# Encoder block of two gated FFNs, a mixing stage and cross-attention

A Trainium2 kernel in raw Bass, and a series of changes to it. Each change is traced through the code, then its result is given.

SyncE streams every weight matrix but `spatial_w` as units of two 128-row tiles by 512 columns into the four slots of `raw`; ScalarE copies each unit into `w_hi`, VectorE subtracts to get `w_lo`, and TensorE multiplies both parts and accumulates in `acc`. Activations are transposed by TensorE into `tp` or `aux`, and ScalarE and VectorE split most of them again into high and low parts, many scaled by columns of `gains`. GpSimd builds the constants, raises mean squares to the power -0.5, applies the affine step and the causal masks, and loads `mem`. Order between engines comes from counting semaphores: `w_loaded`, `w_hi_done`, `w_lo_done` and `w_used` carry the weight ring, and the lists `FILLS`, `AUX`, `STATS`, `SQUARES` and `RESIDUAL` number hand-overs that other semaphores count. At the end ScalarE scales token half 0 of `h`, VectorE scales half 1, and SyncE stores the columns.

## The inputs

The reference program's inputs, by name, type and shape:

~~~text
x: float32 [1, 256, 2048]
mem: float32 [1, 256, 2048]
ffn1_norm: float32 [1, 2048]
ffn1_w_in: float32 [1, 2048, 11264]
ffn1_w_out: float32 [1, 5632, 2048]
mix_norm: float32 [1, 2048]
w_mix_in: float32 [1, 2048, 5120]
ln_v_gain: float32 [1, 1024]
ln_v_bias: float32 [1, 1024]
spatial_w: float32 [1, 8, 128, 128]
spatial_b: float32 [1, 8, 128]
gnorm_a: float32 [1, 1024]
gnorm_b: float32 [1, 1024]
w_mix_out: float32 [1, 2048, 2048]
cross_norm: float32 [1, 2048]
mem_norm: float32 [1, 2048]
w_cq: float32 [1, 2048, 2048]
w_ckv: float32 [1, 2048, 4096]
w_co: float32 [1, 2048, 2048]
ffn2_norm: float32 [1, 2048]
ffn2_w_in: float32 [1, 2048, 11264]
ffn2_w_out: float32 [1, 5632, 2048]
final_norm: float32 [2048]
~~~

## The kernel

This version passes the check below. Parts that the changes do not touch are left out, as marked.

~~~python
from contextlib import ExitStack
import concourse.bass as bass
from concourse import mybir
from concourse.alu_op_type import AluOpType as ALU
P = 128
D = 2048
TOK = 256
FF = 5632
W_GROUP = 1024
HEADS_B = 8
EPS = 1e-6
CH = 512
NT = TOK // P
UK = 2
RING = 4
DC = D // CH
KT = D // P
U8 = KT // UK
FKT = FF // P
U22 = FKT // UK
FJ = FF // CH
FFN1_IN = 0
FFN1_OUT = FFN1_IN + 2 * FJ * U8
MIX_IN = FFN1_OUT + DC * U22
CKV = MIX_IN + 10 * U8
MIX_OUT = CKV + 2 * DC * U8
CQ = MIX_OUT + DC * U8
CO = CQ + DC * U8
FFN2_IN = CO + DC * U8
FFN2_OUT = FFN2_IN + 2 * FJ * U8
UNITS = FFN2_OUT + DC * U22
MIX_COLS = [1024, 1536, 0, 512, 2048, 3072, 2560, 3584, 4096, 4608]
CKV_COLS = [D + CH * c for c in range(DC)] + [CH * c for c in range(DC)]
FILLS = [("x", DC), ("hid1", FJ), ("h1", DC), ("ws", 1), ("mem", DC), ("qk", 4), ("ya0", 1), ("ya1", 1),
         ("ck0", 1), ("yb0", 1), ("ck1", 1), ("yb1", 1), ("ck2", 1), ("ck3", 1),
         ("h2", DC), ("cq", DC), ("h3", DC), ("hid2", FJ)]
PLAIN_FILLS = ("ws", "qk", "ck0", "ck1", "ck2", "ck3", "cq")
AUX = ["gain_x", "gains", "sgu0", "sgu1"]
for _j in range(4):
    AUX += [f"z{_j}", f"cum{_j}", f"av{_j}"]
AUX += ["s0", "pt0", "o0", "s1", "pt1", "o1", "s2", "pt2", "o2", "s3", "pt3", "o3"]
STATS = ["x", "h1", "ln0", "ln1", "mem", "ya", "yb", "h2", "h3", "out"]
SQUARES = [("x", DC), ("h1", DC), ("mem", DC), ("ya", 2), ("yb", 2), ("h2", DC), ("h3", DC), ("out", DC)]
GAIN_ROWS = [("ffn1_norm", 16), ("mix_norm", 16), ("gnorm_a", 8), ("gnorm_b", 8), ("cross_norm", 16),
             ("mem_norm", 16), ("ffn2_norm", 16), ("spatial_b", 8)]
GAIN_AT = {}
for _name, _rows in GAIN_ROWS:
    GAIN_AT[_name] = sum(r for _, r in GAIN_ROWS[:len(GAIN_AT)])
N_GAINS = sum(r for _, r in GAIN_ROWS)
STAGED = [("qk", 4), ("ck", DC), ("cq", DC)]
RESIDUAL = [("x", 1), ("h1", DC), ("h2", DC), ("h3", DC), ("out", DC)]
VALUES = [("bv", 2), ("cv", DC)]
def number(order, name, k=0):
    n = 0
    for other, count in order:
        if other == name:
            return n + k
        n += count
    raise KeyError(name)
def split_number(name, k=0):
    return number([f for f in FILLS if f[0] not in PLAIN_FILLS], name, k)
Y_FILLS = ["ya0", "ya1", "yb0", "yb1"]
Y_GAINS = [GAIN_AT["gnorm_a"], GAIN_AT["gnorm_a"] + 4, GAIN_AT["gnorm_b"], GAIN_AT["gnorm_b"] + 4]
CO_PAIR = ([(0, u) for u in range(U8 - 2)] + [(1, u) for u in range(U8 - 2)]
           + [(0, U8 - 2), (0, U8 - 1), (1, U8 - 2), (1, U8 - 1)])
def ring_distance(u, after_long):
    if u >= RING or not after_long:
        return RING
    return U22 % RING if u < U22 % RING else U22 % RING + RING
# ... lines 70 to 76 left out
def encoder_block(nc, x, mem, ffn1_norm, ffn1_w_in, ffn1_w_out, mix_norm, w_mix_in, ln_v_gain,
# ... lines 78 to 81 left out
    ACT = mybir.ActivationFunctionType
    AX = mybir.AxisListType.X
# ... lines 84 to 87 left out
    with ctx:
        def sb(name, shape, dt=f32, scope=ctx):
            return scope.enter_context(nc.sbuf_tensor(name, shape, dt))
        def sem(name):
            return ctx.enter_context(nc.semaphore(name))
# ... lines 93 to 136 left out
        acc = ctx.enter_context(nc.psum_tensor("acc", [P, 2 * NT, CH], f32))
        tp = ctx.enter_context(nc.psum_tensor("tp", [P, 4, TOK], f32))
        aux = ctx.enter_context(nc.psum_tensor("aux", [P, 2, CH], f32))
# ... lines 140 to 142 left out
        w_lo_done = sem("w_lo_done")
        w_used = sem("w_used")
        t_full = sem("t_full")
        t_hi = sem("t_hi")
        t_read = sem("t_read")
        aux_full = sem("aux_full")
        aux_read = sem("aux_read")
        o_hi = sem("o_hi")
        x_in = [sem(f"x_in{q}") for q in range(DC)]
        gain_x_in = sem("gain_x_in")
        gains_in = sem("gains_in")
        ln_in = sem("ln_in")
        ws_in = sem("ws_in")
        mem_in = sem("mem_in")
        fin_in = sem("fin_in")
        consts = sem("consts")
        silu_done = sem("silu_done")
        hid_done = sem("hid_done")
        staged = sem("staged")
# ... lines 162 to 175 left out
        sp_masked = sem("sp_masked")
        ex_done = sem("ex_done")
        exp_done = sem("exp_done")
        ex_masked = sem("ex_masked")
        yb_done = sem("yb_done")
        cq_done = sem("cq_done")
        nmax_done = sem("nmax_done")
        prob_exp = sem("prob_exp")
        prob_done = sem("prob_done")
        last_done = sem("last_done")
        out_act = sem("out_act")
        out_dve = sem("out_dve")
        out_stored = sem("out_stored")
        act_self = sem("act_self")
        dve_self = sem("dve_self")
        pool_self = sem("pool_self")
        block = ctx.enter_context(nc.Block())
        def stat(name):
            return STATS.index(name)
        def rate(u, length):
            return len(range(u % RING, length, RING))
        @block.sync
        def _(eng):
            def load(w, row, col, first, u, after_long=False, wait=True):
                if wait:
                    eng.wait_ge(w_lo_done, first + (u - ring_distance(u, after_long) + 1))
                src = w[row * UK * P:(row + 1) * UK * P, bass.ds(col, CH)]
                eng.dma_start(raw[:, u % RING], src.rearrange("(k p) n -> p k n", p=P)
                              ).then_inc(w_loaded[u % RING], 16)
            def chunk(w, col, first, after_long=False):
                for u in range(U8):
                    load(w, u, col, first, u, after_long)
            def ffn_in(w, base):
                for u in range(U8):
                    if base == FFN1_IN and u < DC:
                        eng.dma_start(h[:, :, u * CH:(u + 1) * CH],
                                      x[0, :, u * CH:(u + 1) * CH].rearrange("(t p) n -> p t n", p=P)
                                      ).then_inc(x_in[u], 16)
                    load(w, u, 0, base, u, wait=base != FFN1_IN or u >= RING)
                chunk(w, FF, base + U8)
                with eng.Fori(1, FJ) as j:
                    chunk(w, CH * j, base + 2 * U8 * j)
                    chunk(w, CH * j + FF, base + 2 * U8 * j + U8)
            def ffn_out(w, base):
                for u in range(U22):
                    load(w, u, 0, base, u)
                with eng.Fori(1, DC) as n:
                    for u in range(U22):
                        load(w, u, CH * n, base + U22 * n, u, after_long=True)
            ffn_in(ffn1_w_in[0], FFN1_IN)
            ffn_out(ffn1_w_out[0], FFN1_OUT)
            for c, col in enumerate(MIX_COLS):
                chunk(w_mix_in[0], col, MIX_IN + U8 * c, after_long=c == 0)
            for c, col in enumerate(CKV_COLS):
                chunk(w_ckv[0], col, CKV + U8 * c)
            for c in range(DC):
                chunk(w_mix_out[0], CH * c, MIX_OUT + U8 * c)
            for c in range(DC):
                chunk(w_cq[0], CH * c, CQ + U8 * c)
            for pos, (c, u) in enumerate(CO_PAIR):
                load(w_co[0], u, CH * c, CO, pos)
            for c in range(2, DC):
                chunk(w_co[0], CH * c, CO + U8 * c)
            ffn_in(ffn2_w_in[0], FFN2_IN)
            ffn_out(ffn2_w_out[0], FFN2_OUT)
            for n in range(DC):
                for t, done in ((1, out_dve), (0, out_act)):
                    eng.wait_ge(done, n + 1)
                    eng.dma_start(out[0, t * P:(t + 1) * P, n * CH:(n + 1) * CH],
                                  h[:, t, n * CH:(n + 1) * CH]).then_inc(out_stored, 16)
            eng.wait_ge(out_stored, 16 * DC * NT)
        @block.gpsimd
        def _(eng):
            steps = [0]
            def chain(ins):
                steps[0] += 1
                ins.then_inc(pool_self, 1)
                eng.wait_ge(pool_self, steps[0])
            chain(eng.memset(ident[:], 0.0))
            eng.affine_select(out=ident[:], in_=ident[:], compare_op=ALU.not_equal, fill=1.0, base=0,
                              pattern=[[-1, P]], channel_multiplier=1).then_inc(consts, 1)
            chain(eng.memset(ones[:], 1.0))
            eng.affine_select(out=tri[:], in_=ones[:], compare_op=ALU.is_ge, fill=0.0, base=0,
                              pattern=[[-1, P]], channel_multiplier=1).then_inc(consts, 1)
            chain(eng.memset(minus_half[:], -0.5))
            def rstd_of(name, n):
                k = stat(name)
                eng.wait_ge(stat_in, k + 1)
                eng.tensor_tensor(rstd[:, k, 0:n], tot[:, k, 0:n], minus_half[:, 0:n], ALU.pow
                                  ).then_inc(stat_out, 1)
            def affine(half):
                cols = slice(half * CH, (half + 1) * CH)
                v = uv[:, :, W_GROUP + half * CH:W_GROUP + (half + 1) * CH]
                eng.wait_ge(v_norm, half + 1)
                if half == 0:
                    eng.wait_ge(ln_in, 32)
                for t in range(NT):
                    last = eng.tensor_tensor(v[:, t], v[:, t], row_gain[:, 0, cols], ALU.mult)
                chain(last)
                for t in range(NT):
                    last = eng.tensor_tensor(v[:, t], v[:, t], row_gain[:, 1, cols], ALU.add)
                last.then_inc(v_affine, 1)
            def load_mem(q):
                if q:
                    eng.wait_ge(t_full, number(FILLS, "mem", q - 1) + 1)
                    eng.wait_ge(sq_done, number(SQUARES, "mem", q - 1) + 1)
                eng.dma_start(memq[:], mem[0, :, q * CH:(q + 1) * CH].rearrange("(t p) n -> p t n", p=P)
                              ).then_inc(mem_in, 16)
            rstd_of("x", NT)
            eng.dma_start(row_gain[:, 0], ln_v_gain[0:1, :].broadcast_to([P, W_GROUP])
                          ).then_inc(ln_in, 16)
            eng.dma_start(row_gain[:, 1], ln_v_bias[0:1, :].broadcast_to([P, W_GROUP])
                          ).then_inc(ln_in, 16)
            load_mem(0)
            eng.wait_ge(t_read, number(FILLS, "h1", 2) + 1)
            eng.dma_start(stage[:].rearrange("p t (g s) -> p (t g) s", s=P),
                          spatial_w[0].rearrange("g t s -> t g s")).then_inc(ws_in, 16)
            rstd_of("h1", NT)
            rstd_of("ln0", 8)
            load_mem(1)
            affine(0)
            rstd_of("ln1", 8)
            load_mem(2)
            affine(1)
            load_mem(3)
            eng.wait_ge(v_affine, 2)
            eng.dma_start(row_gain[:].rearrange("p a n -> p (a n)"),
                          final_norm.rearrange("(a n) -> a n", a=1).broadcast_to([P, D])
                          ).then_inc(fin_in, 16)
            rstd_of("mem", NT)
            rstd_of("ya", NT)
            for j in range(4):
                for src, ready, done in ((sp, sp_done, sp_masked), (ex, exp_done, ex_masked)):
                    eng.wait_ge(ready, j + 1)
                    for lo in (0, 2 * P):
                        blk = src[:, :, lo:lo + P]
                        last = eng.affine_select(out=blk, in_=blk, compare_op=ALU.is_gt, fill=0.0,
                                                 base=0, pattern=[[0, 2], [1, P]],
                                                 channel_multiplier=-1)
                    last.then_inc(done, 1)
            rstd_of("yb", NT)
            rstd_of("h2", NT)
# ... lines 318 to 320 left out
        def _(eng):
            steps = [0]
            def chain(ins):
                steps[0] += 1
                ins.then_inc(act_self, 1)
                eng.wait_ge(act_self, steps[0])
            def split(base, n, u, length=U8, after_long=False, wait=True):
                loads = slot_loads(base, u % RING) + u // RING + rate(u, length) * n
                eng.wait_ge(w_loaded[u % RING], 16 * loads + 16)
                if wait:
                    eng.wait_ge(w_used, base + length * n + (u - ring_distance(u, after_long) + 1))
                eng.activation(w_hi[:, u % RING], raw[:, u % RING], ACT.Copy).then_inc(w_hi_done, 1)
            def fill_hi(fill, dst, gain=None, src=tp):
                eng.wait_ge(t_full, fill + 1)
                if gain is None:
                    eng.activation(dst, src[:], ACT.Copy).then_inc(t_hi, 1)
                    return
                for i in range(4):
                    last = eng.activation(dst[:, i], src[:, i], ACT.Copy,
                                          scale=gains[:, bass.ds(gain + i, 1)])
                last.then_inc(t_hi, 1)
# ... lines 342 to 348 left out
            def residual_squares(name, n):
                eng.wait_ge(res_done, number(RESIDUAL, name) + n + 1)
                squares(name, n, h[:, :, bass.ds(CH * n, CH)])
# ... lines 352 to 358 left out
            def ffn_in(base, rs, gate_first, hid, first_hi):
                def gate(j, hid_dst):
                    for u in range(U8):
                        split(base, 2 * j, u)
                        if u == 6:
                            fill_hi(number(FILLS, hid) - 1 + j, hid_dst)
                def up(j):
                    for u in range(U8):
                        split(base, 2 * j + 1, u)
                        if u == 3:
                            eng.wait_ge(stat_out, stat(rs) + 1)
                            eng.wait_ge(w_used, base + U8 + 2 * U8 * j)
                            for t in range(NT):
                                last = eng.activation(stage[:, t], acc[:, t], ACT.Silu,
                                                      scale=rstd[:, stat(rs), t:t + 1])
                            last.then_inc(silu_done, 1)
                gate_first()
                up(0)
                with eng.Fori(1, DC + 1) as j:
                    gate(j, first_hi[:, bass.ds(4 * j - 4, 4), :])
                    up(j)
                with eng.Fori(DC + 1, FJ) as j:
                    gate(j, hid_hi[:, bass.ds(4 * j - 4 - KT, 4), :])
                    up(j)
            def ffn_out(base, hid, name, h_hi, gain):
                for u in range(U22):
                    split(base, 0, u, U22)
                    if u == 6:
                        fill_hi(number(FILLS, hid, FJ - 1), hid_hi[:, FKT - KT - 4:FKT - KT])
                with eng.Fori(1, DC) as n:
                    for u in range(U22):
                        split(base, n, u, U22, after_long=True)
                        if u == 4:
                            eng.wait_ge(res_done, number(RESIDUAL, name) + n)
                            squares(name, n - 1, stage[:])
                        if u == 6 and h_hi is not None:
                            fill_hi(number(FILLS, name) - 1 + n,
                                    h_hi[:, bass.ds(4 * n - 4, 4), :], gain - 4 + 4 * n)
            def load_gains(names, done):
                for name, rows in names:
                    g = gain_dram[name]
                    src = g[0] if name == "spatial_b" else g[0].rearrange("(r p) -> r p", p=P)
                    eng.dma_start(gains_raw[GAIN_AT[name]:GAIN_AT[name] + rows, :], src
                                  ).then_inc(done, 16)
            load_gains(GAIN_ROWS[:1], gain_x_in)
            eng.wait_ge(consts, 2)
            eng.activation(nmax[:, 0:1], ones[:, 0:1], ACT.Copy).then_inc(act_self, 1)
            steps[0] += 1
            def first_gate_of_x():
                eng.wait_ge(aux_read, AUX.index("gain_x") + 1)
                at = {0: [0], 2: [1], 4: [2], 5: [3]}
                for u in range(U8):
                    if u == 4:
                        load_gains(GAIN_ROWS[1:], gains_in)
                    for q in at.get(u, []):
                        fill_hi(number(FILLS, "x", q), a_hi[:, 4 * q:4 * q + 4],
                                GAIN_AT["ffn1_norm"] + 4 * q, src=(tp, aux4)[q % 2])
                    split(FFN1_IN, 0, u, wait=u >= RING)
                    if u >= RING:
                        squares("x", u - RING, h[:, :, (u - RING) * CH:(u - RING + 1) * CH])
            ffn_in(FFN1_IN, "x", first_gate_of_x, "hid1", b_hi)
            ffn_out(FFN1_OUT, "hid1", "h1", a_hi, GAIN_AT["mix_norm"])
            for c in range(10):
                first = MIX_IN + U8 * c
                for u in range(U8):
# ... lines 424 to 433 left out
                    if u == 3 and 1 <= c <= 4:
                        if c == 1:
                            eng.wait_ge(stat_out, stat("h1") + 1)
                        eng.wait_ge(w_used, first)
                        col = MIX_COLS[c - 1]
                        for t in range(NT):
# ... lines 440 to 495 left out
            def head_out_hi(head):
                eng.wait_ge(aux_full, AUX.index(f"o{head}") + 1)
                eng.activation(a_hi[:, 4 * head:4 * head + 4], aux4, ACT.Copy).then_inc(o_hi, 1)
# ... lines 499 to 540 left out
            def first_gate_of_h3():
                for u in range(U8):
                    split(FFN2_IN, 0, u)
                    if u == 4:
                        residual_squares("h3", DC - 1)
                    if u == 6:
                        fill_hi(number(FILLS, "h3", 3), b_hi[:, 12:16], GAIN_AT["ffn2_norm"] + 12)
            ffn_in(FFN2_IN, "h3", first_gate_of_h3, "hid2", a_hi)
            ffn_out(FFN2_OUT, "hid2", "out", None, None)
            eng.wait_ge(res_done, number(RESIDUAL, "out", DC - 1) + 1)
            eng.wait_ge(sq_done, number(SQUARES, "out", DC - 1))
            eng.activation(junk[:, 0], h[:, 0, D - CH:D], ACT.Square,
                           accum_out=sq[:, stat("out"), 0, DC - 1:DC]).then_inc(sq_done, 1)
            eng.wait_ge(stat_out, stat("out") + 1)
            for n in range(DC):
                if n == DC - 1:
                    eng.wait_ge(last_done, 2)
                src = stage[:, 0] if n == DC - 1 else h[:, 0, n * CH:(n + 1) * CH]
                eng.activation(h[:, 0, n * CH:(n + 1) * CH], src, ACT.Copy,
                               scale=rstd[:, stat("out"), 0:1]).then_inc(out_act, 1)
        @block.vector
        def _(eng):
            steps = [0]
            def chain(ins):
                steps[0] += 1
                ins.then_inc(dve_self, 1)
                eng.wait_ge(dve_self, steps[0])
            def split(u, count):
                eng.wait_ge(w_hi_done, count + 1)
                eng.tensor_tensor(w_lo[:, u % RING], raw[:, u % RING], w_hi[:, u % RING].bitcast(f32),
                                  ALU.subtract).then_inc(w_lo_done, 1)
            def fill_lo(split_fill, dst, hi, gain=None, src=tp):
                eng.wait_ge(t_hi, split_fill + 1)
                if gain is None:
                    eng.tensor_tensor(dst, src[:], hi.bitcast(f32), ALU.subtract).then_inc(t_read, 1)
                    return
                for i in range(4):
                    last = eng.scalar_tensor_tensor(
                        out=dst[:, i], in0=src[:, i], scalar=gains[:, bass.ds(gain + i, 1)],
                        in1=hi[:, i].bitcast(f32), op0=ALU.mult, op1=ALU.subtract)
                last.then_inc(t_read, 1)
            def fill_copy(fill, dst, scale=1.0):
                eng.wait_ge(t_full, fill + 1)
                eng.tensor_scalar(dst, tp[:], scale, None, ALU.mult).then_inc(t_read, 1)
            def residual(done, acc_at, n, scale=1.0):
                eng.wait_ge(w_used, done)
                cols = h[:, :, bass.ds(CH * n, CH)]
                eng.scalar_tensor_tensor(out=cols, in0=acc[:, bass.ds(NT * acc_at, NT), :], scalar=scale,
                                         in1=cols, op0=ALU.mult, op1=ALU.add).then_inc(res_done, 1)
            def mean_square(name, quarters, width):
                eng.wait_ge(sq_done, number(SQUARES, name, quarters - 1) + 1)
                k = stat(name)
                chain(eng.tensor_reduce(out=tot[:, k, 0:NT], in_=sq[:, k, :, 0:quarters], axis=AX,
                                        op=ALU.add))
                eng.tensor_scalar(tot[:, k, 0:NT], tot[:, k, 0:NT], 1.0 / width, EPS, ALU.mult, ALU.add
                                  ).then_inc(stat_in, 1)
            def values(done, acc_at, rs, dst):
                eng.wait_ge(w_used, done)
                for t in range(NT):
                    last = eng.tensor_scalar(dst[:, t], acc[:, NT * acc_at + t],
                                             rstd[:, stat(rs), t:t + 1], None, ALU.mult)
                last.then_inc(val_done, 1)
            def ffn_in(base, rs, gate_first, hid, first_hi, first_lo):
                def hidden(j):
                    eng.wait_ge(silu_done, silus[base] + 1 + j)
                    eng.wait_ge(w_used, base + 2 * U8 + 2 * U8 * j)
                    for t in range(NT):
                        last = eng.scalar_tensor_tensor(
                            out=stage[:, t], in0=acc[:, NT + t], scalar=rstd[:, stat(rs), t:t + 1],
                            in1=stage[:, t], op0=ALU.mult, op1=ALU.mult)
                    last.then_inc(hid_done, 1)
                def gate(j, hi, lo):
                    for u in range(U8):
                        split(u, base + 2 * U8 * j + u)
                        if u == 3:
                            hidden(j - 1)
                        if u == 6:
                            fill_lo(split_number(hid) - 1 + j, lo, hi)
                def up(j):
                    for u in range(U8):
                        split(u, base + 2 * U8 * j + U8 + u)
                        if u == 0 and isinstance(j, int) and rs == "x":
                            mean_square("x", DC, D)
                        if u == 4 and isinstance(j, int) and rs == "x":
                            eng.wait_ge(aux_full, AUX.index("gains") + 1)
                            eng.tensor_copy(gains[:, GAIN_ROWS[0][1]:], aux[:, 0, GAIN_ROWS[0][1]:N_GAINS]
                                            ).then_inc(aux_read, 1)
                gate_first()
                up(0)
                with eng.Fori(1, DC + 1) as j:
                    gate(j, first_hi[:, bass.ds(4 * j - 4, 4), :], first_lo[:, bass.ds(4 * j - 4, 4), :])
                    up(j)
                with eng.Fori(DC + 1, FJ) as j:
                    gate(j, hid_hi[:, bass.ds(4 * j - 4 - KT, 4), :],
                         hid_lo[:, bass.ds(4 * j - 4 - KT, 4), :])
                    up(j)
                return hidden
            silus = {FFN1_IN: 0, FFN2_IN: FJ}
            def ffn_out(base, hidden, hid, name, hi, lo, gain):
                for u in range(U22):
                    split(u, base + u)
                    if u == 3:
                        hidden(FJ - 1)
                    if u == 6:
                        fill_lo(split_number(hid, FJ - 1), hid_lo[:, FKT - KT - 4:FKT - KT],
                                hid_hi[:, FKT - KT - 4:FKT - KT])
                if name == "out":
                    eng.wait_ge(fin_in, 16)
                with eng.Fori(1, DC) as n:
                    for u in range(U22):
                        split(u, base + U22 * n + u)
                        if u == 3:
                            eng.wait_ge(w_used, base + U22 * n)
                            eng.scalar_tensor_tensor(
                                out=stage[:], in0=acc[:, bass.ds(NT * ((n - 1) % 2), NT), :], scalar=0.5,
                                in1=h[:, :, bass.ds(CH * n - CH, CH)], op0=ALU.mult, op1=ALU.add
                                ).then_inc(res_done, 1)
                        if u == 5:
                            eng.wait_ge(res_done, number(RESIDUAL, name) + n)
                            cols = h[:, :, bass.ds(CH * n - CH, CH)]
                            if hi is not None:
                                eng.tensor_scalar(cols, stage[:], 1.0, None, ALU.mult)
                            for t in range(NT if hi is None else 0):
                                eng.tensor_tensor(cols[:, t:t + 1], stage[:, t:t + 1],
                                                  final_gain[:, :, bass.ds(CH * n - CH, CH)], ALU.mult)
                        if u == 6 and hi is not None:
                            fill_lo(split_number(name) - 1 + n, lo[:, bass.ds(4 * n - 4, 4), :],
                                    hi[:, bass.ds(4 * n - 4, 4), :], gain - 4 + 4 * n)
            eng.wait_ge(aux_full, AUX.index("gain_x") + 1)
            eng.tensor_copy(gains[:, 0:GAIN_ROWS[0][1]], aux[:, 0, 0:GAIN_ROWS[0][1]]
                            ).then_inc(aux_read, 1)
            eng.sem_inc(res_done, 1)
            def first_gate_of_x():
                at = {0: [0], 2: [1], 4: [2], 5: [3]}
                for u in range(U8):
                    for q in at.get(u, []):
                        fill_lo(split_number("x", q), a_lo[:, 4 * q:4 * q + 4],
                                a_hi[:, 4 * q:4 * q + 4], GAIN_AT["ffn1_norm"] + 4 * q,
                                src=(tp, aux4)[q % 2])
                    split(u, u)
# ... lines 681 to 820 left out
            def row_maxima(head):
                eng.wait_ge(aux_full, AUX.index(f"s{head}") + 1)
                chain(eng.tensor_reduce(out=nmax[:], in_=aux4[:, 0:NT], axis=AX, op=ALU.max))
                eng.tensor_scalar(nmax[:], nmax[:], -1.0, None, ALU.mult).then_inc(nmax_done, 1)
# ... lines 825 to 832 left out
            def copy_prob_t(head):
                eng.wait_ge(aux_full, AUX.index(f"pt{head}") + 1)
                eng.tensor_copy(prob_t[:], aux4[:, 2:4]).then_inc(aux_read, 1)
            def head_out_lo(head):
                eng.wait_ge(o_hi, head + 1)
                g = 4 * head
                eng.tensor_tensor(a_lo[:, g:g + 4], aux4, a_hi[:, g:g + 4].bitcast(f32), ALU.subtract
                                  ).then_inc(aux_read, 1)
            def copy_q_t(head):
                eng.wait_ge(t_full, number(FILLS, "cq", head) + 1)
                chain(eng.tensor_scalar(cq_t[:], tp[:], float(CH) ** -0.5, None, ALU.mult))
                eng.sem_inc(cq_done, 1)
                eng.sem_inc(t_read, 1)
# ... lines 846 to 892 left out
                    split(u, FFN2_IN + u)
                    if u == 3:
                        residual(FFN2_IN, 1, DC - 1)
                    if u == 6:
                        fill_lo(split_number("h3", 3), b_lo[:, 12:16], b_hi[:, 12:16],
                                GAIN_AT["ffn2_norm"] + 12)
                        mean_square("h3", DC, D)
            hidden = ffn_in(FFN2_IN, "h3", first_gate_of_h3, "hid2", a_hi, a_lo)
            ffn_out(FFN2_OUT, hidden, "hid2", "out", None, None, None)
            eng.wait_ge(w_used, UNITS)
            for t, done in ((0, res_done), (1, last_done)):
                c = h[:, t, D - CH:D]
                eng.scalar_tensor_tensor(out=c, in0=acc[:, NT + t], scalar=0.5, in1=c, op0=ALU.mult,
                                         op1=ALU.add).then_inc(done, 1)
            eng.wait_ge(last_done, 1)
            chain(eng.tensor_tensor_reduce(out=junk[:, 1], in0=c, in1=c, scale=1.0, scalar=0.0,
                                           op0=ALU.mult, op1=ALU.add,
                                           accum_out=sq[:, stat("out"), 1, DC - 1:DC]))
            mean_square("out", DC, D)
            eng.wait_ge(res_done, number(RESIDUAL, "out", DC - 1) + 1)
            for t in range(NT):
                last = eng.tensor_tensor(stage[:, t], h[:, t, D - CH:D], final_gain[:, 0, D - CH:D],
                                         ALU.mult)
            last.then_inc(last_done, 1)
            eng.wait_ge(last_done, 2)
            eng.wait_ge(stat_out, stat("out") + 1)
            for n in range(DC):
                src = stage[:, 1] if n == DC - 1 else h[:, 1, n * CH:(n + 1) * CH]
                eng.tensor_scalar(h[:, 1, n * CH:(n + 1) * CH], src, rstd[:, stat("out"), 1:2], None,
                                  ALU.mult).then_inc(out_dve, 1)
        @block.tensor
        def _(eng):
            def products(unit, slot, k_of, acc_at, start, stop):
                eng.wait_ge(w_lo_done, unit + 1)
                for i in range(UK):
                    x_hi, x_lo = k_of(i)
                    for t in range(NT):
# ... lines 930 to 934 left out
                        last = eng.matmul(dst, x_lo[:, rows], w_hi[:, slot, i], start=False,
                                          stop=stop and i == UK - 1)
                last.then_inc(w_used, 1)
            def unit_d(first, u, hi, lo, acc_at):
                products(first + u, u % RING,
                         lambda i: (hi[:, UK * u + i], lo[:, UK * u + i]), acc_at, u == 0, u == U8 - 1)
            def fill(srcs, dst=tp):
                for k in range(4):
                    for t in range(NT):
                        last = eng.transpose(dst[:, k, t * P:(t + 1) * P], srcs(k, t), ident[:])
                last.then_inc(t_full, 1)
            def from_stage(k, t):
                return stage[:, t, k * P:(k + 1) * P]
            def ffn_in(base, hi, lo, gate_first, hid):
                def up(j):
                    if not isinstance(j, int):
                        eng.wait_ge(hid_done, silus[base] + j)
                    for u in range(U8):
                        unit_d(base + 2 * U8 * j + U8, u, hi, lo, 1)
                gate_first()
                up(0)
                with eng.Fori(1, FJ) as j:
                    eng.wait_ge(silu_done, silus[base] + j)
                    for u in range(U8):
                        unit_d(base + 2 * U8 * j, u, hi, lo, 0)
                        if u == 2:
                            eng.wait_ge(hid_done, silus[base] + j)
                            eng.wait_ge(t_read, number(FILLS, hid) - 1 + j)
                            fill(from_stage)
                    up(j)
            silus = {FFN1_IN: 0, FFN2_IN: FJ}
            def ffn_out(base, in_base, hi, lo, hid, name, transposed):
                def k_tile(k):
                    return (hi[:, k], lo[:, k]) if k < KT else (hid_hi[:, k - KT], hid_lo[:, k - KT])
                def unit(n, u, acc_at):
                    products(base + U22 * n + u, u % RING, lambda i: k_tile(UK * u + i), acc_at,
                             u == 0, u == U22 - 1)
                eng.wait_ge(silu_done, silus[in_base] + FJ)
                for u in range(U22):
                    if u == U22 - 2:
                        eng.wait_ge(t_read, number(FILLS, hid, FJ - 1) + 1)
                    unit(0, u, 0)
                    if u == 2:
                        eng.wait_ge(hid_done, silus[in_base] + FJ)
                        eng.wait_ge(t_read, number(FILLS, hid, FJ - 1))
                        fill(from_stage)
                with eng.Fori(1, DC) as n:
                    eng.wait_ge(res_done, number(RESIDUAL, name) - 1 + n)
                    for u in range(U22):
                        unit(n, u, n % 2)
                        if u == 2 and transposed:
                            eng.wait_ge(res_done, number(RESIDUAL, name) + n)
                            eng.wait_ge(t_read, number(FILLS, name) - 1 + n)
                            fill(from_stage)
            def fill_h(name, res, n):
                eng.wait_ge(res_done, number(RESIDUAL, res, n) + 1)
                eng.wait_ge(t_read, number(FILLS, name, n))
                fill(lambda k, t: h[:, t, CH * n + k * P:CH * n + (k + 1) * P])
            def fill_stage(name, k, count):
                eng.wait_ge(staged, count)
                eng.wait_ge(t_read, number(FILLS, name, k))
                fill(from_stage)
            eng.wait_ge(consts, 2)
            for _ in range(6):
                eng.matmul(acc[:, 2 * NT - 1, 0:P], ones[:], ones[:], start=True, stop=True)
            eng.wait_ge(gain_x_in, 16)
            rows = GAIN_ROWS[0][1]
            eng.transpose(aux[:, 0, 0:rows], gains_raw[0:rows, :], ident[0:rows, 0:rows]
                          ).then_inc(aux_full, 1)
            def fill_x(q):
                eng.wait_ge(x_in[q], 16)
                if q == 1:
                    eng.wait_ge(aux_read, AUX.index("gain_x") + 1)
                if q >= 2:
                    eng.wait_ge(t_read, number(FILLS, "x", q - 2) + 1)
                fill(lambda k, t: h[:, t, CH * q + k * P:CH * q + (k + 1) * P], (tp, aux4)[q % 2])
            def first_gate_of_x():
                fill_x(0)
                fill_x(1)
                for u in range(U8):
                    if u in (2, 3):
                        fill_x(u)
                    if u % 2 == 0:
                        eng.wait_ge(t_read, number(FILLS, "x", u // 2) + 1)
                    unit_d(FFN1_IN, u, a_hi, a_lo, 0)
                eng.wait_ge(gains_in, 16 * len(GAIN_ROWS[1:]))
                eng.wait_ge(t_read, number(FILLS, "x", 3) + 1)
                eng.transpose(aux[:, 0, 0:N_GAINS], gains_raw[0:N_GAINS, :], ident[0:N_GAINS, 0:N_GAINS]
                              ).then_inc(aux_full, 1)
            ffn_in(FFN1_IN, a_hi, a_lo, first_gate_of_x, "hid1")
            ffn_out(FFN1_OUT, FFN1_IN, b_hi, b_lo, "hid1", "h1", True)
            for c in range(10):
                first = MIX_IN + U8 * c
                if c == 0:
                    eng.wait_ge(res_done, number(RESIDUAL, "h1", 2) + 1)
                if c == 1:
                    eng.wait_ge(res_done, number(RESIDUAL, "h1", 3) + 1)
                if 2 <= c <= 5:
                    eng.wait_ge(gelu_done, c - 1)
                if 6 <= c:
                    eng.wait_ge(staged, number(STAGED, "qk", c - 6) + 1)
                for u in range(U8):
                    if c == 0 and u % 2 == 0:
                        eng.wait_ge(t_read, number(FILLS, "h1", u // 2) + 1)
                    unit_d(first, u, a_hi, a_lo, c % 2)
                    if u == 1 and 4 <= c <= 5:
                        half = c - 4
                        eng.wait_ge(v_affine, half + 1)
                        eng.wait_ge(aux_read, AUX.index(f"sgu{half}"))
                        if half == 0:
                            eng.wait_ge(ws_done, 1)
                            eng.wait_ge(t_read, number(FILLS, "x", 3) + 1)
                        for g in range(4):
                            at = W_GROUP + (4 * half + g) * P
# ... lines 1049 to 1061 left out
                    if u == 4 and 1 <= c <= 4:
                        eng.wait_ge(mem_in, 16 * c)
                        eng.wait_ge(t_read, number(FILLS, "mem", c - 1))
                        fill(lambda k, t: memq[:, t, k * P:(k + 1) * P])
            for c in range(2 * DC):
# ... lines 1067 to 1071 left out
                for u in range(U8):
                    if c == 0 and u % 2 == 0:
                        eng.wait_ge(t_read, number(FILLS, "mem", u // 2) + 1)
                    unit_d(first, u, b_hi, b_lo, c % 2)
                    if u == 1 and c < 4:
                        if c % 2 == 0:
                            eng.wait_ge(t_read, number(FILLS, "qk", 3) + 1)
                        eng.wait_ge(aux_read, AUX.index(f"z{c}"))
                        for a in range(2):
                            q_t, k_t = qk_t[:, 2 * c + a], qk_t[:, HEADS_B + 2 * c + a]
                            eng.matmul(aux[:, a, 0:TOK], k_t[:, 0:P], q_t, start=True, stop=True)
                            last = eng.matmul(aux[:, a, TOK:384], k_t[:, P:TOK], q_t[:, P:TOK],
                                              start=True, stop=True)
                        last.then_inc(aux_full, 1)
                    if u == 5 and c < 4:
                        eng.wait_ge(sp_masked, c + 1)
                        eng.wait_ge(aux_read, AUX.index(f"cum{c}"))
                        for a in range(2):
                            eng.matmul(aux[:, a, 0:TOK], tri[:], sp[:, a, 0:TOK], start=True, stop=False)
                            eng.matmul(aux[:, a, P:TOK], ones[:], sp[:, a, TOK:384], start=False,
                                       stop=True)
                            last = eng.matmul(aux[:, a, TOK:384], tri[:], sp[:, a, TOK:384], start=True,
                                              stop=True)
                        last.then_inc(aux_full, 1)
                    if u == 7 and c < 4:
                        eng.wait_ge(ex_masked, c + 1)
                        eng.wait_ge(val_done, number(VALUES, "bv", 1) + 1)
                        eng.wait_ge(aux_read, AUX.index(f"av{c}"))
                        mixed = aux[:, 0].rearrange("p (a t d) -> p a t d", a=2, t=NT)
                        for a in range(2):
# ... lines 1102 to 1106 left out
                            last = eng.matmul(mixed[:, a, 1], ex[:, a, TOK:384], vb[:, 1, head],
                                              start=False, stop=True)
                        last.then_inc(aux_full, 1)
                    if (c, u) in ((0, 2), (0, 5)):
                        k0 = 0 if u == 2 else 4
                        eng.wait_ge(ya_done, 3)
                        eng.wait_ge(t_read, number(FILLS, Y_FILLS[k0 // 4]))
                        fill(lambda k, t: uv[:, t, (k0 + k) * P:(k0 + k + 1) * P])
                    if (c, u) in ((5, 5), (6, 5)):
# ... lines 1116 to 1213 left out
INPUTS = ["x", "mem", "ffn1_norm", "ffn1_w_in", "ffn1_w_out", "mix_norm", "w_mix_in", "ln_v_gain",
          "ln_v_bias", "spatial_w", "spatial_b", "gnorm_a", "gnorm_b", "w_mix_out", "cross_norm",
          "mem_norm", "w_cq", "w_ckv", "w_co", "ffn2_norm", "ffn2_w_in", "ffn2_w_out", "final_norm"]
def kernel(**inputs):
# ... lines 1218 to 1222 left out
    for name in INPUTS:
        a = np.ascontiguousarray(inputs[name])
        arrays["in_" + name] = a
        args.append(nc.dram_tensor("in_" + name, a.shape, mybir.dt.from_np(a.dtype),
                                   kind="ExternalInput").ap())
    out = nc.dram_tensor("out_h", (1, TOK, D), mybir.dt.float32, kind="ExternalOutput").ap()
# ... lines 1229 to 1232 left out
~~~

## The check

Each version is built for the chip and then run in the instruction-level simulator with its race detector on. The run must end, and the outputs must be finite and agree with the reference within bounds. A version can fail by a data race (a PSUM bank conflict among them), a semaphore race, a deadlock, NaN or inf, wrong values, a read of memory that it has not written, or a refusal by the build. The simulator fills memory that was never written with NaN and refuses most reads of bytes that still belong to an earlier tile.

## Change 1, to the kernel above

~~~diff
--- before.py
+++ after.py
@@ -35,7 +35,7 @@
          ("ck0", 1), ("yb0", 1), ("ck1", 1), ("yb1", 1), ("ck2", 1), ("ck3", 1),
          ("h2", DC), ("cq", DC), ("h3", DC), ("hid2", FJ)]
 PLAIN_FILLS = ("ws", "qk", "ck0", "ck1", "ck2", "ck3", "cq")
-AUX = ["gain_x", "gains", "sgu0", "sgu1"]
+AUX = ["gains", "sgu0", "sgu1"]
 for _j in range(4):
     AUX += [f"z{_j}", f"cum{_j}", f"av{_j}"]
 AUX += ["s0", "pt0", "o0", "s1", "pt1", "o1", "s2", "pt2", "o2", "s3", "pt3", "o3"]
@@ -239,11 +239,11 @@
             ffn_in(ffn2_w_in[0], FFN2_IN)
             ffn_out(ffn2_w_out[0], FFN2_OUT)
             for n in range(DC):
-                for t, done in ((1, out_dve), (0, out_act)):
-                    eng.wait_ge(done, n + 1)
-                    eng.dma_start(out[0, t * P:(t + 1) * P, n * CH:(n + 1) * CH],
-                                  h[:, t, n * CH:(n + 1) * CH]).then_inc(out_stored, 16)
-            eng.wait_ge(out_stored, 16 * DC * NT)
+                eng.wait_ge(out_act, n + 1)
+                eng.wait_ge(out_dve, n + 1)
+                eng.dma_start(out[0, :, n * CH:(n + 1) * CH].rearrange("(t p) n -> p t n", p=P),
+                              h[:, :, n * CH:(n + 1) * CH]).then_inc(out_stored, 16)
+            eng.wait_ge(out_stored, 16 * DC)
         @block.gpsimd
         def _(eng):
             steps = [0]
@@ -292,11 +292,11 @@
                           spatial_w[0].rearrange("g t s -> t g s")).then_inc(ws_in, 16)
             rstd_of("h1", NT)
             rstd_of("ln0", 8)
+            affine(0)
             load_mem(1)
-            affine(0)
             rstd_of("ln1", 8)
+            affine(1)
             load_mem(2)
-            affine(1)
             load_mem(3)
             eng.wait_ge(v_affine, 2)
             eng.dma_start(row_gain[:].rearrange("p a n -> p (a n)"),
@@ -394,22 +394,15 @@
                         if u == 6 and h_hi is not None:
                             fill_hi(number(FILLS, name) - 1 + n,
                                     h_hi[:, bass.ds(4 * n - 4, 4), :], gain - 4 + 4 * n)
-            def load_gains(names, done):
-                for name, rows in names:
-                    g = gain_dram[name]
-                    src = g[0] if name == "spatial_b" else g[0].rearrange("(r p) -> r p", p=P)
-                    eng.dma_start(gains_raw[GAIN_AT[name]:GAIN_AT[name] + rows, :], src
-                                  ).then_inc(done, 16)
-            load_gains(GAIN_ROWS[:1], gain_x_in)
-            eng.wait_ge(consts, 2)
-            eng.activation(nmax[:, 0:1], ones[:, 0:1], ACT.Copy).then_inc(act_self, 1)
-            steps[0] += 1
+            for name, rows in GAIN_ROWS:
+                g = gain_dram[name]
+                src = g[0] if name == "spatial_b" else g[0].rearrange("(r p) -> r p", p=P)
+                eng.dma_start(gains_raw[GAIN_AT[name]:GAIN_AT[name] + rows, :], src
+                              ).then_inc(gains_in, 16)
             def first_gate_of_x():
-                eng.wait_ge(aux_read, AUX.index("gain_x") + 1)
+                eng.wait_ge(aux_read, AUX.index("gains") + 1)
                 at = {0: [0], 2: [1], 4: [2], 5: [3]}
                 for u in range(U8):
-                    if u == 4:
-                        load_gains(GAIN_ROWS[1:], gains_in)
                     for q in at.get(u, []):
                         fill_hi(number(FILLS, "x", q), a_hi[:, 4 * q:4 * q + 4],
                                 GAIN_AT["ffn1_norm"] + 4 * q, src=(tp, aux4)[q % 2])
@@ -666,9 +659,8 @@
                         if u == 6 and hi is not None:
                             fill_lo(split_number(name) - 1 + n, lo[:, bass.ds(4 * n - 4, 4), :],
                                     hi[:, bass.ds(4 * n - 4, 4), :], gain - 4 + 4 * n)
-            eng.wait_ge(aux_full, AUX.index("gain_x") + 1)
-            eng.tensor_copy(gains[:, 0:GAIN_ROWS[0][1]], aux[:, 0, 0:GAIN_ROWS[0][1]]
-                            ).then_inc(aux_read, 1)
+            eng.wait_ge(aux_full, AUX.index("gains") + 1)
+            eng.tensor_copy(gains[:], aux[:, 0, 0:N_GAINS]).then_inc(aux_read, 1)
             eng.sem_inc(res_done, 1)
             def first_gate_of_x():
                 at = {0: [0], 2: [1], 4: [2], 5: [3]}
@@ -899,22 +891,12 @@
                         mean_square("h3", DC, D)
             hidden = ffn_in(FFN2_IN, "h3", first_gate_of_h3, "hid2", a_hi, a_lo)
             ffn_out(FFN2_OUT, hidden, "hid2", "out", None, None, None)
-            eng.wait_ge(w_used, UNITS)
-            for t, done in ((0, res_done), (1, last_done)):
-                c = h[:, t, D - CH:D]
-                eng.scalar_tensor_tensor(out=c, in0=acc[:, NT + t], scalar=0.5, in1=c, op0=ALU.mult,
-                                         op1=ALU.add).then_inc(done, 1)
-            eng.wait_ge(last_done, 1)
-            chain(eng.tensor_tensor_reduce(out=junk[:, 1], in0=c, in1=c, scale=1.0, scalar=0.0,
-                                           op0=ALU.mult, op1=ALU.add,
-                                           accum_out=sq[:, stat("out"), 1, DC - 1:DC]))
-            mean_square("out", DC, D)
+            residual(UNITS, 1, DC - 1, 0.5)
             eng.wait_ge(res_done, number(RESIDUAL, "out", DC - 1) + 1)
             for t in range(NT):
                 last = eng.tensor_tensor(stage[:, t], h[:, t, D - CH:D], final_gain[:, 0, D - CH:D],
                                          ALU.mult)
-            last.then_inc(last_done, 1)
-            eng.wait_ge(last_done, 2)
+            mean_square("out", DC, D)
             eng.wait_ge(stat_out, stat("out") + 1)
             for n in range(DC):
                 src = stage[:, 1] if n == DC - 1 else h[:, 1, n * CH:(n + 1) * CH]
@@ -995,16 +977,13 @@
                 eng.wait_ge(t_read, number(FILLS, name, k))
                 fill(from_stage)
             eng.wait_ge(consts, 2)
-            for _ in range(6):
-                eng.matmul(acc[:, 2 * NT - 1, 0:P], ones[:], ones[:], start=True, stop=True)
-            eng.wait_ge(gain_x_in, 16)
-            rows = GAIN_ROWS[0][1]
-            eng.transpose(aux[:, 0, 0:rows], gains_raw[0:rows, :], ident[0:rows, 0:rows]
+            eng.wait_ge(gains_in, 16 * len(GAIN_ROWS))
+            eng.transpose(aux[:, 0, 0:N_GAINS], gains_raw[0:N_GAINS, :], ident[0:N_GAINS, 0:N_GAINS]
                           ).then_inc(aux_full, 1)
             def fill_x(q):
                 eng.wait_ge(x_in[q], 16)
                 if q == 1:
-                    eng.wait_ge(aux_read, AUX.index("gain_x") + 1)
+                    eng.wait_ge(aux_read, AUX.index("gains") + 1)
                 if q >= 2:
                     eng.wait_ge(t_read, number(FILLS, "x", q - 2) + 1)
                 fill(lambda k, t: h[:, t, CH * q + k * P:CH * q + (k + 1) * P], (tp, aux4)[q % 2])
~~~

The change loads and transposes all norm gains in one step at the start, reorders `affine` and `load_mem`, merges each column block's output stores, and moves the last residual to the shared helper `residual`, dropping VectorE's squares of half 1. Two things are to be checked: whether the increments of `aux_full` and `aux_read` match the shortened `AUX` order, and whether the remaining increments of `last_done` and `sq_done` satisfy every wait on them.

`AUX` now numbers "gains" 0, "sgu0" 1 and "sgu1" 2. TensorE transposes all 104 gain rows first and raises `aux_full` to 1, but the transpose that closes `first_gate_of_x` stays and raises it to 2. VectorE also copies twice, at its start and in `up(0)` at `u == 4`, so `aux_read` reaches 2.

A consumer that counts by `AUX` waits for its index plus 1, as `row_maxima` shows, so 2 stands for a finished `sgu0`. That count is there during the first FFN, while the `sgu0` matmuls, issued at `c` 4 of the mix loop, bring 3. VectorE may therefore read `aux` while TensorE still writes its four groups there. The Trainium skill's page "PSUM — Partial Sum Buffer" calls such a pair a collision, and here it is a data race.

`sq_done` still gets its last increment, from ScalarE's half 0. But `sq` for half 1 loses its writer, and `last_done` loses both increments while ScalarE keeps `eng.wait_ge(last_done, 2)`. Both faults lie after FFN2, so the race on `aux` is met first.

Verdict: it fails with a data race.

Result: the version failed with a data race.

~~~text
PsumBankConflict: PSUM bank conflict (core 0): DVE READ(aux) and the earlier PE WRITE(aux) both use PSUM bank 6, partitions 0-31, and nothing orders them: the earlier instruction is PE instruction #3764 and engine DVE is only synchronized with PE instructions through #3762. Two engines may not access one 2048-byte PSUM bank within the same 32-partition quadrant at the same time, reads included and whether or not their bytes overlap (here partitions 0-127 on PE and 0-127 on DVE): the bank is one single-ported RAM per partition and the hardware does not arbitrate. On trn2 the NEFF runs to completion and NRT reports TRAINIUM_NC_ERROR_TYPE_PSUM_COLLISION (NRT_EXEC_COMPLETED_WITH_ERR, code 1004), a colliding read can return corrupted data and a colliding Activation or DVE write is mostly dropped; measured for every pairing of a PE write, an Activation read or write and a DVE read or write in one block, clean across quadrants and across banks. Order the two with a semaphore wait, or put them on different banks. (neuron-cc's scheduler fences such pairs, in a pass concourse does not run; Tile serializes the accesses to each PSUM bank.)
[cut]
~~~

## Change 2, to the kernel above

~~~diff
--- before.py
+++ after.py
@@ -239,11 +239,11 @@
             ffn_in(ffn2_w_in[0], FFN2_IN)
             ffn_out(ffn2_w_out[0], FFN2_OUT)
             for n in range(DC):
-                for t, done in ((1, out_dve), (0, out_act)):
-                    eng.wait_ge(done, n + 1)
-                    eng.dma_start(out[0, t * P:(t + 1) * P, n * CH:(n + 1) * CH],
-                                  h[:, t, n * CH:(n + 1) * CH]).then_inc(out_stored, 16)
-            eng.wait_ge(out_stored, 16 * DC * NT)
+                eng.wait_ge(out_act, n + 1)
+                eng.wait_ge(out_dve, n + 1)
+                eng.dma_start(out[0, :, n * CH:(n + 1) * CH].rearrange("(t p) n -> p t n", p=P),
+                              h[:, :, n * CH:(n + 1) * CH]).then_inc(out_stored, 16)
+            eng.wait_ge(out_stored, 16 * DC)
         @block.gpsimd
         def _(eng):
             steps = [0]
@@ -547,14 +547,9 @@
                         fill_hi(number(FILLS, "h3", 3), b_hi[:, 12:16], GAIN_AT["ffn2_norm"] + 12)
             ffn_in(FFN2_IN, "h3", first_gate_of_h3, "hid2", a_hi)
             ffn_out(FFN2_OUT, "hid2", "out", None, None)
-            eng.wait_ge(res_done, number(RESIDUAL, "out", DC - 1) + 1)
-            eng.wait_ge(sq_done, number(SQUARES, "out", DC - 1))
-            eng.activation(junk[:, 0], h[:, 0, D - CH:D], ACT.Square,
-                           accum_out=sq[:, stat("out"), 0, DC - 1:DC]).then_inc(sq_done, 1)
+            residual_squares("out", DC - 1)
             eng.wait_ge(stat_out, stat("out") + 1)
             for n in range(DC):
-                if n == DC - 1:
-                    eng.wait_ge(last_done, 2)
                 src = stage[:, 0] if n == DC - 1 else h[:, 0, n * CH:(n + 1) * CH]
                 eng.activation(h[:, 0, n * CH:(n + 1) * CH], src, ACT.Copy,
                                scale=rstd[:, stat("out"), 0:1]).then_inc(out_act, 1)
@@ -621,10 +616,6 @@
                         split(u, base + 2 * U8 * j + U8 + u)
                         if u == 0 and isinstance(j, int) and rs == "x":
                             mean_square("x", DC, D)
-                        if u == 4 and isinstance(j, int) and rs == "x":
-                            eng.wait_ge(aux_full, AUX.index("gains") + 1)
-                            eng.tensor_copy(gains[:, GAIN_ROWS[0][1]:], aux[:, 0, GAIN_ROWS[0][1]:N_GAINS]
-                                            ).then_inc(aux_read, 1)
                 gate_first()
                 up(0)
                 with eng.Fori(1, DC + 1) as j:
@@ -995,8 +986,6 @@
                 eng.wait_ge(t_read, number(FILLS, name, k))
                 fill(from_stage)
             eng.wait_ge(consts, 2)
-            for _ in range(6):
-                eng.matmul(acc[:, 2 * NT - 1, 0:P], ones[:], ones[:], start=True, stop=True)
             eng.wait_ge(gain_x_in, 16)
             rows = GAIN_ROWS[0][1]
             eng.transpose(aux[:, 0, 0:rows], gains_raw[0:rows, :], ident[0:rows, 0:rows]
~~~

The change merges each column block's two output stores, calls `residual_squares` for the last "out" block, and removes a `last_done` wait, the copy of the later `gains` columns and six opening matmuls. Two things are to be checked: whether ScalarE's reads of `h` and `stage` follow VectorE's writes, and whether `gains` is fully written and `aux_read` reaches every count awaited after the "gains" transpose.

The merged store waits for `n + 1` on both `out_act` and `out_dve`, and four DMAs give the 64 awaited. `residual_squares("out", DC - 1)` waits for `res_done` 17 and passes both token halves of `h` to `squares`. VectorE's tail raises `res_done` after half 0 only; half 1 is signalled on `last_done`, so its read is unordered. `stage` is written after `mean_square("out", DC, D)`, and ScalarE, held only by `stat_out`, does not wait for that write either. Both faults stand at the end of FFN2.

`gains` takes 104 columns. The one remaining copy writes `gains[:, 0:GAIN_ROWS[0][1]]`, columns 0 to 15. In the `ffn_out` of FFN1, at `n` 1 and `u == 6`, ScalarE calls `fill_hi` with `gain - 4 + 4 * n` = 16 - 4 + 4 = 16 and scales by column 16, which nothing has written.

That read precedes the FFN2 tail. It also precedes `c` 4 of the mix loop, where TensorE needs `aux_read` 2 and only one of the two gain copies is left. The version fails on unwritten `gains`.

Verdict: it reads memory that it has not written, or goes out of bounds.

Result: the version read memory that it had not written, or went out of bounds.

~~~text
RuntimeError: Attempt to read data for sbuf tensor gains (id: 22) accessed memory that's uninitialized
~~~

## Change 3, to the kernel above

~~~diff
--- before.py
+++ after.py
@@ -239,11 +239,11 @@
             ffn_in(ffn2_w_in[0], FFN2_IN)
             ffn_out(ffn2_w_out[0], FFN2_OUT)
             for n in range(DC):
-                for t, done in ((1, out_dve), (0, out_act)):
-                    eng.wait_ge(done, n + 1)
-                    eng.dma_start(out[0, t * P:(t + 1) * P, n * CH:(n + 1) * CH],
-                                  h[:, t, n * CH:(n + 1) * CH]).then_inc(out_stored, 16)
-            eng.wait_ge(out_stored, 16 * DC * NT)
+                eng.wait_ge(out_act, n + 1)
+                eng.wait_ge(out_dve, n + 1)
+                eng.dma_start(out[0, :, n * CH:(n + 1) * CH].rearrange("(t p) n -> p t n", p=P),
+                              h[:, :, n * CH:(n + 1) * CH]).then_inc(out_stored, 16)
+            eng.wait_ge(out_stored, 16 * DC)
         @block.gpsimd
         def _(eng):
             steps = [0]
@@ -995,8 +995,6 @@
                 eng.wait_ge(t_read, number(FILLS, name, k))
                 fill(from_stage)
             eng.wait_ge(consts, 2)
-            for _ in range(6):
-                eng.matmul(acc[:, 2 * NT - 1, 0:P], ones[:], ones[:], start=True, stop=True)
             eng.wait_ge(gain_x_in, 16)
             rows = GAIN_ROWS[0][1]
             eng.transpose(aux[:, 0, 0:rows], gains_raw[0:rows, :], ident[0:rows, 0:rows]
~~~

The change stores both token halves of each output column block with one DMA instead of two, and removes six opening matmuls of `ones` into `acc`. Two things are to be checked: whether each store starts after both halves of `h` are final and `out_stored` reaches exactly the awaited total, and whether every part of `acc` that is read is first written by a later matmul with `start` set.

ScalarE's closing loop writes `h[:, 0, n * CH:(n + 1) * CH]` and raises `out_act` by 1 in each of four steps; VectorE's does the same for `h[:, 1, n * CH:(n + 1) * CH]` with `out_dve`. The merged store of block `n` waits for `n + 1` on both, and later steps touch other columns, so it reads final data. The rearrangement sends partition p of half t to row 128t + p, the row that the two separate stores used. Four DMAs add 16 each, so `out_stored` reaches 64, which is `16 * DC`.

`acc` has four banks of 512 fp32, and the removed matmuls wrote 128 columns of bank 3. The next group there is `up(0)`, units 8 to 15, whose `unit_d` passes `u == 0` as `start`. By the Trainium skill's page "PSUM — Partial Sum Buffer", such a matmul clears the bank's written bits and overwrites, so earlier content is not needed. VectorE's first read, `in0=acc[:, NT + t]`, waits for `w_used` 16, after all eight units. The removed matmuls carried no increment, so every count stands.

Verdict: it passes the check.

Result: the version passed the check.

## Change 4, on top of change 3

~~~diff
--- before.py
+++ after.py
@@ -995,6 +995,8 @@
                 eng.wait_ge(t_read, number(FILLS, name, k))
                 fill(from_stage)
             eng.wait_ge(consts, 2)
+            for _ in range(6):
+                eng.matmul(acc[:, 2 * NT - 1, 0:P], ones[:], ones[:], start=True, stop=True)
             eng.wait_ge(gain_x_in, 16)
             rows = GAIN_ROWS[0][1]
             eng.transpose(aux[:, 0, 0:rows], gains_raw[0:rows, :], ident[0:rows, 0:rows]
~~~

The change adds six matmuls of `ones` by `ones` into the last bank of `acc`, placed after the wait on `consts` and before the wait on `gain_x_in`. Two things are to be checked: whether the wait on `consts` guarantees that `ones` is fully written before TensorE reads it, and whether the values left in `acc` are overwritten before any engine reads that bank.

GpSimd writes `ones` with `chain(eng.memset(ones[:], 1.0))`, the second link of its chain, and waits for `pool_self` 2 before it issues the `affine_select` that reads `ones` into `tri`. That select gives the second increment of `consts`; the select on `ident` gives the first. The Trainium skill's page "GPSIMD Engine Reference" states that an instruction completes when all eight cores' writes have landed. `consts` 2 therefore implies a complete `ones`, and `eng.wait_ge(consts, 2)` stands directly in front of the new loop.

The six matmuls write 128.0 into columns 0 to 127 of bank 3 and carry no `then_inc`, so no count changes. TensorE's matmuls complete in program order, and the next group in that bank is `up(0)`, units 8 to 15, where `unit_d` passes `u == 0` as `start` and so overwrites. VectorE's first read there, `in0=acc[:, NT + t]`, waits for `w_used` 16. ScalarE's Silu reads `acc[:, t]`, which is banks 0 and 1. No reader meets the 128.0, and no other engine touches bank 3 while the six run.

Verdict: it passes the check.

Result: the version passed the check.
